# A change to a kernel

A Trainium2 kernel in raw Bass. Each change is traced through the code before it is run; then its result is given, and at the end why.

## The inputs

From the reference program:

~~~python
D_MODEL = 1024
BATCH = 1
SEQ = 128
DEPTH = 2
DEC_BATCH = 1
DEC_SEQ = 512
PAST_LEN = 128
GRID_W = 64
EPS = 1e-6
ROPE_BASE = 10000.0
Q_BLOCK = 128
N_BRANCH = 4
BRANCH_W = D_MODEL // 4
NA_HEADS = 4
NA_HEAD_DIM = 64
NA_KH = 8
NA_KW = 16
MLA_HEADS = 4
MLA_NOPE = 64
MLA_ROPE = 32
MLA_V = 64
MLA_Q_RANK = 384
MLA_KV_RANK = 256
DF_HEADS = 4
DF_HD = 32
DF_V = 64
SSM_HEADS = 4
SSM_P = 64
SSM_GROUPS = 2
SSM_N = 64
SSM_CONV = 3
SSM_CHUNK = 128
SSM_CONV_DIM = SSM_HEADS * SSM_P + 2 * SSM_GROUPS * SSM_N
N_EXPERTS = 16
EXPERT_FF = 1024
CAP_FACTOR = 2
IN_WIDTHS = (NA_HEADS * NA_HEAD_DIM, NA_HEADS * NA_HEAD_DIM, NA_HEADS * NA_HEAD_DIM,
             MLA_Q_RANK, MLA_KV_RANK, MLA_ROPE,
             DF_HEADS * 2 * DF_HD, DF_HEADS * 2 * DF_HD, DF_HEADS * DF_V,
             SSM_HEADS * SSM_P, SSM_HEADS * SSM_P, SSM_GROUPS * SSM_N, SSM_GROUPS * SSM_N, 2 * SSM_HEADS,
             N_BRANCH * D_MODEL)
IN_WIDTH = sum(IN_WIDTHS)
~~~

The reference program's inputs, by name, type and shape:

~~~text
x_prompt: float32 [1, 128, 1024]
x_sample: float32 [1, 512, 1024]
cache_na_k: float32 [1, 2, 128, 4, 64]
cache_na_v: float32 [1, 2, 128, 4, 64]
cache_mla_ckv: float32 [1, 2, 128, 256]
cache_mla_krope: float32 [1, 2, 128, 32]
cache_df_k: float32 [1, 2, 128, 4, 2, 32]
cache_df_v: float32 [1, 2, 128, 4, 64]
state_ssm: float32 [1, 2, 2, 4, 64, 64]
c: float32 [1, 1024]
c_ctx: float32 [1024]
mod_w: float32 [2, 1024, 6144]
mod_b: float32 [2, 6144]
norm1_g: float32 [2, 1024]
norm2_g: float32 [2, 1024]
w_in: float32 [2, 1024, 7080]
na_rel_bias: float32 [2, 4, 15, 31]
mla_q_norm_g: float32 [2, 384]
mla_kv_norm_g: float32 [2, 256]
mla_w_uq: float32 [2, 384, 384]
mla_w_ukv: float32 [2, 256, 512]
df_lambda: float32 [2, 4, 32]
df_subln_g: float32 [2, 64]
ssm_conv_w: float32 [2, 3, 512]
ssm_conv_b: float32 [2, 512]
ssm_dt_bias: float32 [2, 2, 4]
ssm_a_log: float32 [2, 2, 4]
ssm_d: float32 [2, 4]
ssm_norm_g: float32 [2, 256]
w_branch: float32 [2, 4, 256, 1024]
w_out: float32 [2, 1024, 1024]
router_w: float32 [2, 1024, 16]
exp_w_gate: float32 [2, 16, 1024, 1024]
exp_w_up: float32 [2, 16, 1024, 1024]
exp_w_down: float32 [2, 16, 1024, 1024]
final_norm_g: float32 [1024]
~~~

## The kernel

This version passes the check below. Parts that the changes do not touch are left out, as marked.

~~~python
import math
from contextlib import ExitStack, contextmanager
import numpy as np
import concourse.bass as bass
from concourse import mybir
F32 = mybir.dt.float32
F32R = mybir.dt.float32r
ALU = mybir.AluOpType
ACT = mybir.ActivationFunctionType
AXX = mybir.AxisListType.X
P = 128
D = 1024
KD = D // P
SAMPLE, PROMPT, CTX = 512, 128, 128
T = SAMPLE + PROMPT
NT = T // P
KEYS = SAMPLE + CTX + PROMPT
OWN_P = SAMPLE + CTX
DEPTH = 2
# ... lines 20 to 26 left out
SLOTS = CAP_S + CAP_P
# ... lines 28 to 35 left out
class Count:
    def __init__(self, sem):
        self.sem, self.n = sem, 0
# ... lines 39 to 42 left out
    def link(self, eng, ins):
        self.mark(ins)
        eng.wait_ge(self.sem, self.n)
class Load:
    def __init__(self, sem):
        self.sem, self.n = sem, 0
# ... lines 49 to 55 left out
def stage(nc):
    with ExitStack() as own:
        sems = []
        def sem(name):
            s = own.enter_context(nc.semaphore(name))
            sems.append(s.num)
            return s
        def sb(name, shape, dt=F32):
            return own.enter_context(nc.sbuf_tensor(name, shape, dt))
        block = ExitStack()
        b = block.enter_context(nc.Block())
# ... lines 67 to 69 left out
def layer_row(ap, layer):
    names = " ".join(f"d{i}" for i in range(len(ap.shape) - 1))
    first, rest = ("d0", names.split(" ", 1)[1] if " " in names else "")
    return ap[bass.ds(layer, 1)].rearrange(f"l {names} -> (l {first}) {rest}".strip())
def chunk_columns(vec):
    return vec.rearrange("(c p) -> p c", p=P)
# ... lines 76 to 91 left out
SX_S, SX_P = 1, SAMPLE + 3
def pcol(t):
    return t * P if t < NT - 1 else SAMPLE + 2
def build(nc, io):
    with ExitStack() as whole:
        def sb(name, shape, dt=F32):
            return whole.enter_context(nc.sbuf_tensor(name, shape, dt))
        g = {}
        g["ps"] = whole.enter_context(nc.psum_tensor("ps", [P, 8, 512], F32))
        g["cst"] = sb("cst", [P, C_END])
        g["x"] = sb("x", [P, KD, T])
        g["h"] = sb("h", [P, KD, T])
        g["vec"] = sb("vec", [P, V_END])
        g["cond"] = sb("cond", [P, KD, 2])
        g["mod"] = sb("mod", [P, 48, 2])
        g["gs1"] = sb("gs1", [P, KD, 2])
        g["gs2"] = sb("gs2", [P, KD, 2])
# ... lines 109 to 116 stand in the diff
        with nc.Fori(0, DEPTH) as layer:
            modulation(nc, io, g, layer)
            with ExitStack() as heads, ExitStack() as branches:
                in_weights = ExitStack()
                tensor(in_weights, "in_raw", IN_RAW, side="right")
                norm(nc, g, "n1", g["gs1"], g["mod"][:, 0:8, :], lambda sp: [load_in(sp, io, g, layer, i) for i in range(IN_RAW[1])])
                tensor(heads, "sx", [P, 4, SXW])
                tensor(heads, "sz", [P, 2, T])
                tensor(heads, "dtr", [P, NT, 8])
                with ExitStack() as attn:
                    tensor(attn, "kt", [P, K_N, KEYS])
                    tensor(attn, "qt", [P, 4, T])
                    tensor(attn, "v", [P, 6, 512])
                    tensor(attn, "cq", [P, 3, T])
                    projections(nc, io, g, layer)
                    in_weights.close()
                    tensor(branches, "br", [P, 4, 2, T], side="right")
                    for name, shape in (("qn", [P, 2, T]), ("qr", [P, T]), ("kn", [P, 2, KEYS]), ("mv", [P, 6, 256]),
                                        ("bias", [P, HEADS, 16, GRID_W])):
                        tensor(attn, name, shape)
                    latent_heads(nc, io, g, layer)
                    attention(nc, io, g, layer)
                tensor(branches, "merge_raw", MERGE_RAW, side="right")
                ssm(nc, io, g, layer)
                heads.close()
                merge(nc, io, g, layer)
            norm(nc, g, "n2", g["gs2"], g["mod"][:, 24:32, :])
            with ExitStack() as moe:
                tensor(moe, "expert_raw", EXPERT_RAW)
                tensor(moe, "rows", [SLOTS, NE], mybir.dt.uint32)
                tensor(moe, "weight", [SLOTS, NE])
                with ExitStack() as route:
                    for name, shape in (("htok", [P, NT, D]), ("pos", [P, NT, NE]), ("aff", [P, NT, NE])):
                        tensor(route, name, shape)
# ... lines 151 to 160 stand in the diff
    c, n = in_unit(i)
    sp.dma_start(g["in_raw"][:, i % 2, :, 0:n], layer_row(io["w_mix"], layer).rearrange("(k p) n -> p k n", p=P)[:, :, c:c + n]).then_inc(
        g["in_raw_loaded"][i % 2], 16)
GATE_UNITS, OUT_UNITS = 4 * KD // 2, KD // 2
def merge_loads(i):
    return 32 if i < GATE_UNITS else 16
def load_merge(sp, io, g, layer, i):
    raw, loaded, W = g["merge_raw"][:, i % 2], g["merge_raw_loaded"][i % 2], MERGE_RAW[3]
    if i < GATE_UNITS:
        w_gate = layer_row(io["w_in"], layer)[:, O_GATE:IN_W].rearrange("(k p) n -> p k n", p=P)
        n, c = divmod(i * W, D)
        sp.dma_start(raw[:, 0:KD], w_gate[:, :, i * W:(i + 1) * W]).then_inc(loaded, 16)
        w_branch = layer_row(io["w_branch"], layer).rearrange("n (k p) d -> n p k d", p=P)
        sp.dma_start(raw[:, KD:KD + 2], w_branch[n][:, :, c:c + W]).then_inc(loaded, 16)
    else:
        c = (i - GATE_UNITS) * W
        sp.dma_start(raw[:, 0:KD], layer_row(io["w_out"], layer).rearrange("(k p) n -> p k n", p=P)[:, :, c:c + W]).then_inc(loaded, 16)
EXPERT_UNITS = 6
def load_expert(sp, io, g, layer, e, matrix, half, slot):
    src = io[("exp_w_gate", "exp_w_up", "exp_w_down")[matrix]][bass.ds(layer, 1)]
    src = src[:, e:e + 1] if isinstance(e, int) else src[:, bass.ds(e, 1)]
    columns = slice(half * 512, (half + 1) * 512)
    sp.dma_start(g["expert_raw"][:, slot], src.rearrange("l e (k p) n -> p (l e k) n", p=P)[:, :, columns]).then_inc(
# ... lines 184 to 189 stand in the diff
            start_loads.start(sp, g["cst"][:], io["cst"])
# ... lines 191 to 202 stand in the diff
        th2 = sb("mod_tanh_gated", [P, KD, 2])
        sc = sb("mod_sc", [P, KD, 2])
# ... lines 205 to 228 stand in the diff
                    act.activation(whi[:, i % SPLIT], raw[:, n % RAW, KH * (i % 2):KH * (i % 2 + 1)], ACT.Copy).then_inc(w_hi_ready, 1)
        @block.tensor
        def _(pe):
            pe.wait_ge(silu.sem, 4)
            def columns(n):
                pe.wait_ge(rows_done, n + 1)
                for j in range(4 * n, 4 * n + 4):
                    last = pe.matmul(ps[:, 7, 2 * j:2 * j + 2], rows[:, j * P:(j + 1) * P], cst[0:4, C_PAIR:C_PAIR + 2],
                                     start=True, stop=True)
                last.then_inc(cols_done, 1)
            for n in range(NCH):
                if n >= 4:
                    pe.wait_ge(rows_done, n - 3)
                for i in (2 * n, 2 * n + 1):
                    pe.wait_ge(w_lo_ready, i + 1)
                    for kk in range(KH):
                        k = KH * (i % 2) + kk
# ... lines 246 to 250 left out
            columns(NCH - 1)
        @block.vector
        def _(v):
            v.wait_ge(tanh_done, 1)
            silu.link(v, v.scalar_tensor_tensor(out=th2[:], in0=th[:], scalar=1.0, in1=g["cond"][:], op0=ALU.add, op1=ALU.mult))
            silu.link(v, v.tensor_scalar(sc[:], th2[:], 0.5, None, ALU.mult))
            silu.link(v, v.tensor_copy(scs[:, :, 0:2], sc[:]))
            silu.link(v, v.tensor_tensor(scs[:, :, 2:4], sc[:], scs[:, :, 0:2].bitcast(F32), ALU.subtract))
# ... lines 259 to 261 left out
            for n in range(NCH):
                for i in (2 * n, 2 * n + 1):
                    v.wait_ge(w_hi_ready, i + 1)
                    v.tensor_tensor(wlo[:, i % SPLIT], raw[:, n % RAW, KH * (i % 2):KH * (i % 2 + 1)],
                                    whi[:, i % SPLIT].bitcast(F32), ALU.subtract).then_inc(w_lo_ready, 1)
                if n >= 1:
                    copy_rows(n - 1)
            copy_rows(NCH - 1)
            v.wait_ge(cols_done, NCH)
            v.wait_ge(vec_loaded, 16)
            silu.link(v, v.tensor_tensor(mod[:], ps[:, 7, 0:96].rearrange("p (a b) -> p a b", b=2),
                                         vec[:, V_MODB:V_MODB + 48].unsqueeze(2).broadcast_to([P, 48, 2]), ALU.add))
            for gs, first, gain in ((g["gs1"], 8, V_N1), (g["gs2"], 32, V_N2)):
                silu.mark(v.scalar_tensor_tensor(
                    out=gs[:], in0=mod[:, first:first + 8, :], scalar=1.0,
                    in1=vec[:, gain:gain + 8].unsqueeze(2).broadcast_to([P, KD, 2]), op0=ALU.add, op1=ALU.mult))
def norm(nc, g, name, gain, shift, fetch=None, store=None):
    ps, x, h, cst = g["ps"], g["x"], g["h"], g["cst"]
    with stage(nc) as (block, sem, sb):
# ... lines 281 to 289 left out
        def _(sp):
            if fetch:
                fetch(sp)
            if store is not None:
                for k in range(KD):
                    sp.wait_ge(h_ready, k + 1)
                    sp.dma_start(store[:, k], h[:, k]).then_inc(stored, 16)
                sp.wait_ge(stored, 16 * KD)
        @block.scalar
        def _(act):
# ... lines 300 to 305 left out
            if shift is not None:
                for k in range(KD):
                    act.wait_ge(xn_ready, k + 1)
                    act.activation(h[:, k, 0:SAMPLE], xn[:, k % 4, 0:SAMPLE], ACT.Identity,
                                   bias=shift[:, k, 0:1], scale=gain[:, k, 0:1]).then_inc(h_ready, 1)
# ... lines 311 to 340 left out
def projections(nc, io, g, layer):
    ps, h = g["ps"], g["h"]
    kt, qt, v_sb, sx, sz = g["kt"], g["qt"], g["v"], g["sx"], g["sz"]
    raw, raw_loaded = g["in_raw"], g["in_raw_loaded"]
    RAW, SPLIT, WV = 2, 2, IN_RAW[3]
# ... lines 346 to 361 left out
    with stage(nc) as (block, sem, sb):
# ... lines 363 to 366 left out
        h_hi_ready, h_lo_ready, w_hi_ready, w_lo_ready, ctx_loaded, chunk_done, copied_v, copied_a, pads = (
# ... lines 368 to 371 left out
        def _(sp):
            ctx.start(sp, kt[:, :, SAMPLE:OWN_P], layer_row(io["ctx_k"], layer))
            ctx.start(sp, v_sb[:, 4, :], layer_row(io["ctx_v"], layer))
            for i in range(RAW, NU):
                sp.wait_ge(w_lo_ready, i - RAW + 1)
# ... lines 377 to 379 left out
        def _(pe):
# ... lines 381 to 383 left out
            for i in range(FEATURE_CHUNKS):
                s, b = (i // 2) % SPLIT, 2 * (i % 4)
                cols = slice((i % 2) * P, (i % 2 + 1) * P)
                if i % 2 == 0:
                    pe.wait_ge(w_lo_ready, i // 2 + 1)
# ... lines 389 to 398 left out
            pe.wait_ge(w_lo_ready, NU)
# ... lines 400 to 432 left out
        def _(v):
            def split_lo(i):
                v.wait_ge(w_hi_ready, i + 1)
                n = width(i)
                v.tensor_tensor(wlo[:, i % SPLIT, :, 0:n], raw[:, i % RAW, :, 0:n],
                                whi[:, i % SPLIT, :, 0:n].bitcast(F32), ALU.subtract).then_inc(w_lo_ready, 1)
# ... lines 439 to 445 left out
        def _(act):
            def split_hi(i):
                act.wait_ge(raw_loaded[i % RAW], layer * (16 * NU // RAW) + 16 * (i // RAW + 1))
# ... lines 449 to 451 left out
                act.activation(whi[:, i % SPLIT, :, 0:n], raw[:, i % RAW, :, 0:n], ACT.Copy).then_inc(w_hi_ready, 1)
# ... lines 453 to 462 left out
def latent_heads(nc, io, g, layer):
    ps, cst, vec, kt, qt, cq = g["ps"], g["cst"], g["vec"], g["kt"], g["qt"], g["cq"]
    qn, qr, kn, mv = g["qn"], g["qr"], g["kn"], g["mv"]
    SPLIT = ((0, SAMPLE, 0), (SAMPLE, T, OWN_P))
    def pair(b, n=T):
        return ps[:, b:b + 2].rearrange("p a b -> p (a b)")[:, 0:n]
    with stage(nc) as (block, sem, sb):
# ... lines 470 to 482 left out
        units = []
        for c in range(3):
            dst = qn[:, c, :] if c < 2 else qr[:]
            units.append(([(dst, 0, T)], 3,
                          lambda k, c=c: wuq[:, k, c * P:(c + 1) * P], lambda k, a, z: cq[:, k, a:z], T))
        for c in range(2):
            units.append(([(kn[:, c, :], 0, KEYS)], 2,
                          lambda k, c=c: wukv[:, k, c * P:(c + 1) * P], lambda k, a, z: kt[:, K_CKV + k, a:z], KEYS))
        for t in range(6):
            units.append(([(mv[:, t, :], 0, 256)], 2,
                          lambda k, t=t: kt[:, K_CKV + k, t * P:(t + 1) * P], lambda k, a, z: wukv[:, k, 256 + a:256 + z], 256))
        NU = len(units)
# ... lines 495 to 497 left out
        def _(sp):
            sp.dma_start(g["bias"][:], layer_row(io["bias"], layer)).then_inc(bias_loaded, 16)
            up.start(sp, wuq[:], layer_row(io["w_uq"], layer).rearrange("(k p) n -> p k n", p=P))
            up.start(sp, wukv[:], layer_row(io["w_ukv"], layer).rearrange("(k p) n -> p k n", p=P))
            sp.wait_ge(normed.sem, 1 + 3 + 4)
            sp.dma_start(layer_row(io["new_k"], layer), kt[:, :, OWN_P:KEYS]).then_inc(out_done, 16)
            sp.dma_start(layer_row(io["new_v"], layer), g["v"][:, 5, :]).then_inc(out_done, 16)
# ... lines 505 to 512 left out
        def _(act):
# ... lines 514 to 521 left out
            for i in range(NU):
                act.wait_ge(up_done, i + 1)
                for dst, a, z in units[i][0]:
                    act.activation(dst, pair(2 * (i % 3), z), ACT.Copy).then_inc(up_copied, 1)
        @block.tensor
        def _(pe):
# ... lines 528 to 544 left out
            for i, (dsts, nk, lhs, rhs, n) in enumerate(units):
# ... lines 546 to 557 left out
        def _(v):
# ... lines 559 to 574 left out
            normed.link(v, v.reciprocal(rstd[:], rstd[:]))
            for c in range(3):
                normed.mark(v.scalar_tensor_tensor(out=cq[:, c, :], in0=cq[:, c, :], scalar=vec[:, V_QG + c:V_QG + c + 1],
                                                   in1=rstd[:, 0, :], op0=ALU.mult, op1=ALU.mult))
            for c in range(2):
                for a, z, ka in SPLIT:
                    dst = kt[:, K_CKV + c, ka:ka + z - a]
                    normed.mark(v.scalar_tensor_tensor(out=dst, in0=dst, scalar=vec[:, V_KVG + c:V_KVG + c + 1],
# ... lines 583 to 585 left out
def attention(nc, io, g, layer):
    ps, cst, vec, kt, qt, br = g["ps"], g["cst"], g["vec"], g["kt"], g["qt"], g["br"]
    qn, qr, kn, mv, vv, bias = g["qn"], g["qr"], g["kn"], g["mv"], g["v"], g["bias"]
    NA, MLA, DF = range(3)
    units = []
    for branch in (NA, MLA, DF):
        for hd in range(HEADS):
            lo, c = 64 * (hd % 2), hd // 2
            for t in range(NT):
                for comp in range(2 if branch == DF else 1):
                    if branch == NA:
                        parts = [(qt[lo:lo + 64, c, :], kt[lo:lo + 64, K_NA + c, :])]
                    elif branch == MLA:
                        parts = [(qn[lo:lo + 64, c, :], kn[lo:lo + 64, c, :]),
                                 (qr[32 * hd:32 * hd + 32, :], kt[32 * hd:32 * hd + 32, K_KR, :])]
                    else:
                        d0 = lo + 32 * comp
                        parts = [(qt[d0:d0 + 32, 2 + c, :], kt[d0:d0 + 32, K_DF + c, :])]
                    vals = mv[:, :, 64 * hd:64 * hd + 64] if branch == MLA else \
                        vv[:, :, (256 if branch == DF else 0) + 64 * hd:(256 if branch == DF else 0) + 64 * hd + 64]
                    units.append(dict(branch=branch, hd=hd, t=t, comp=comp, parts=parts, vals=vals,
                                      scale=(64 ** -0.5, 96 ** -0.5, 32 ** -0.5)[branch],
                                      biased=branch == NA and t < NT - 1,
                                      last=branch != DF or comp == 1,
                                      keys=(0, OWN_P) if t < NT - 1 else (OWN_P, KEYS)))
    NU = len(units)
    outs, n = [], 0
    for u in units:
        outs.append(n)
        n += u["last"]
    NO = n
    def scores(u, n):
        return ps[:, 2 * (u % 2):2 * (u % 2) + 2].rearrange("p a b -> p (a b)")[:, 0:n]
    def out_place(u):
        x = units[u]
        lo = 64 * (x["hd"] % 2)
        return (br[lo:lo + 64, x["branch"], x["hd"] // 2, x["t"] * P:(x["t"] + 1) * P],
                ps[lo:lo + 64, 6 + outs[u] % 2, 0:P])
    with stage(nc) as (block, sem, sb):
        biased = sb("biased_scores", [P, 2, OWN_P])
        prob = sb("prob", [P, 3, OWN_P])
        pt = sb("prob_turned", [P, 2, OWN_P])
        mx = sb("row_max", [P, 2])
        nm = sb("neg_max", [P, 2])
        rowsum = sb("row_sum", [P, 3])
        rec = sb("row_rec", [P, 3])
        lp = sb("lam_prod", [P, 2, 32])
        ls = sb("lam_sum", [P, 2])
        le = sb("lam_exp", [P, 2])
        ld = sb("lam_diff", [P, 1])
        neglam = sb("neg_lam", [P, 1])
        sub = sb("sub_gain", [P, 1])
        dsq = sb("df_sq", [P, 2, T])
        dms = sb("df_ms", [P, 2, T])
        droot = sb("df_root", [P, 2, T])
        (lam_sum_ready, lam_exp_ready, scores_done, neg_max_ready, exp_done, prob_ready,
         turned, turned_copied, out_done, out_copied, df_sq_ready, df_sums_done, df_ms_ready, df_root_ready) = (
            sem(n) for n in ("lam_sum_ready", "lam_exp_ready", "scores_done",
                             "neg_max_ready", "exp_done", "prob_ready", "prob_turned_done", "turned_copied", "out_done",
                             "out_copied", "df_sq_ready", "df_sums_done", "df_ms_ready", "df_root_ready"))
        chain = Count(sem("attention_vector_chain"))
        @block.tensor
        def _(pe):
            def score(u):
                x = units[u]
                if u >= 2:
                    pe.wait_ge(exp_done, u - 1)
                k0, k1 = x["keys"]
                for a in range(k0, k1, 512):
                    z = min(a + 512, k1)
                    dst = scores(u, z - k0)[:, a - k0:z - k0]
                    for i, (q, k) in enumerate(x["parts"]):
                        last = pe.matmul(dst, q[:, x["t"] * P:(x["t"] + 1) * P], k[:, a:z],
                                         start=(i == 0), stop=(i == len(x["parts"]) - 1))
                last.then_inc(scores_done, 1)
            def turn(u):
                x = units[u]
                pe.wait_ge(prob_ready, u + 1)
                if outs[u] >= 1:
                    pe.wait_ge(turned_copied, outs[u])
                for b in range((x["keys"][1] - x["keys"][0]) // P):
                    last = pe.transpose(ps[:, 4:6].rearrange("p a b -> p (a b)")[:, b * P:(b + 1) * P],
                                        prob[:, u % 3, b * P:(b + 1) * P], cst[:, C_ID:C_ID + P])
                last.then_inc(turned, 1)
            def values(u):
                x = units[u]
# ... lines 672 to 679 left out
            for i in range(NU + 3):
                if i < NU:
                    score(i)
                if 2 <= i < NU + 2 and units[i - 2]["last"]:
                    turn(i - 2)
                if i >= 3 and units[i - 3]["last"]:
# ... lines 686 to 692 left out
        def _(act):
            act.wait_ge(lam_sum_ready, 1)
            act.activation(le[:], ls[:], ACT.Exp).then_inc(lam_exp_ready, 1)
            for i in range(NU + 2):
                if i < NU:
                    x = units[i]
                    n = x["keys"][1] - x["keys"][0]
                    act.wait_ge(neg_max_ready, i + 1)
                    if i >= 3 and units[i - 3]["last"]:
                        act.wait_ge(turned, outs[i - 3] + 1)
                    elif i >= 3:
                        act.wait_ge(prob_ready, i - 1)
                    src = biased[:, i % 2, 0:n] if x["biased"] else scores(i, n)
                    act.activation(prob[:, i % 3, 0:n], src, ACT.Exp, bias=nm[:, i % 2:i % 2 + 1],
                                   scale=1.0 if x["biased"] else x["scale"],
                                   accum_out=rowsum[:, i % 3:i % 3 + 1]).then_inc(exp_done, 1)
                if i >= 2 and units[i - 2]["last"]:
                    u = i - 2
                    n = units[u]["keys"][1] - units[u]["keys"][0]
# ... lines 712 to 721 left out
        def _(v):
            lam = vec[:, V_LAM:V_LAM + 128].rearrange("p (a b d) -> p a b d", a=2, b=2)
            chain.link(v, v.tensor_tensor(lp[:], lam[:, :, 0, :], lam[:, :, 1, :], ALU.mult))
            v.tensor_reduce(ls[:], lp[:], AXX, ALU.add).then_inc(lam_sum_ready, 1)
            chain.mark(v.tensor_scalar(sub[:], vec[:, V_SUB:V_SUB + 1], vec[:, V_LI + 1:V_LI + 2], None, ALU.mult))
            v.wait_ge(lam_exp_ready, 1)
            chain.link(v, v.tensor_tensor(ld[:], le[:, 1:2], le[:, 0:1], ALU.subtract))
            chain.link(v, v.tensor_tensor(neglam[:], ld[:], vec[:, V_LI:V_LI + 1], ALU.subtract))
            def maximum(u):
                x = units[u]
                n = x["keys"][1] - x["keys"][0]
                v.wait_ge(scores_done, u + 1)
                if u >= 2:
                    v.wait_ge(exp_done, u - 1)
                src = scores(u, n)
                if x["biased"]:
                    off = 7 - 2 * x["t"]
                    chain.mark(v.scalar_tensor_tensor(
                        out=biased[:, u % 2, 0:SAMPLE], in0=src[:, 0:SAMPLE], scalar=x["scale"],
                        in1=bias[:, x["hd"], off:off + ROWS, :].rearrange("p a b -> p (a b)"), op0=ALU.mult, op1=ALU.add))
                    chain.link(v, v.tensor_scalar(biased[:, u % 2, SAMPLE:n], src[:, SAMPLE:n], x["scale"], None, ALU.mult))
                    src = biased[:, u % 2, 0:n]
                chain.link(v, v.tensor_reduce(mx[:, u % 2:u % 2 + 1], src, AXX, ALU.max))
                v.tensor_scalar(nm[:, u % 2:u % 2 + 1], mx[:, u % 2:u % 2 + 1], -1.0 if x["biased"] else -x["scale"],
                                None, ALU.mult).then_inc(neg_max_ready, 1)
            def normalise(u):
                x = units[u]
                n = x["keys"][1] - x["keys"][0]
                v.wait_ge(exp_done, u + 1)
                r = rec[:, u % 3:u % 3 + 1]
                chain.link(v, v.reciprocal(r, rowsum[:, u % 3:u % 3 + 1]))
                if x["comp"] == 1:
                    chain.link(v, v.tensor_tensor(r, r, neglam[:, 0:1], ALU.mult))
                    v.wait_ge(prob_ready, u)
                    v.scalar_tensor_tensor(out=prob[:, u % 3, 0:n], in0=prob[:, u % 3, 0:n], scalar=r, in1=prob[:, (u - 1) % 3, 0:n],
                                           op0=ALU.mult, op1=ALU.add).then_inc(prob_ready, 1)
                else:
                    v.tensor_scalar(prob[:, u % 3, 0:n], prob[:, u % 3, 0:n], r, None, ALU.mult).then_inc(prob_ready, 1)
            def copy_out(u):
                if units[u]["last"]:
                    v.wait_ge(out_done, outs[u] + 1)
                    dst, src = out_place(u)
                    v.tensor_copy(dst, src).then_inc(out_copied, 1)
# ... lines 765 to 775 left out
            chain.link(v, v.reciprocal(droot[:], droot[:]))
            chain.mark(v.scalar_tensor_tensor(out=br[:, DF], in0=br[:, DF], scalar=sub[:, 0:1], in1=droot[:],
                                              op0=ALU.mult, op1=ALU.mult))
def ssm(nc, io, g, layer):
    ps, cst, vec, sx, sz, br = g["ps"], g["cst"], g["vec"], g["sx"], g["sz"], g["br"]
# ... lines 781 to 783 left out
    with stage(nc) as (block, sem, sb):
# ... lines 785 to 808 left out
        chain = Count(sem("ssm_vector_chain"))
# ... lines 810 to 816 left out
        def _(sp):
            sp.dma_start(state[:, 0], layer_row(io["state"], layer)).then_inc(state_loaded, 16)
# ... lines 819 to 821 left out
            sp.dma_start(layer_row(io["new_state"], layer), state[:, 1]).then_inc(state_out, 16)
            sp.wait_ge(state_out, 16)
        @block.scalar
        def _(act):
            act.activation(ea[:], vec[:, V_ALOG:V_ALOG + 8], ACT.Exp)
            act.wait_ge(dt_arg, 1)
            act.activation(dte[:], dtn[:], ACT.Exp).then_inc(dt_exp, 1)
            act.activation(thz[:], sz[:], ACT.Tanh, scale=0.5).then_inc(z_tanh, 1)
            act.wait_ge(conv_ready, 1)
            act.activation(th[:], xc[:], ACT.Tanh, scale=0.5).then_inc(conv_tanh, 1)
# ... lines 832 to 928 left out
        def _(v):
            link = lambda ins: chain.link(v, ins)
            link(v.tensor_tensor(dtu[:], g["dtr"][:], vec[:, V_DTB:V_DTB + 8].unsqueeze(1).broadcast_to([P, NT, 8]), ALU.add))
            link(v.tensor_scalar(dtn[:], dtu[:], -1.0, None, ALU.mult))
            v.tensor_tensor(dtn[:], dtu[:], dtn[:], ALU.min).then_inc(dt_arg, 1)
            for c in range(4):
                w = [vec[:, V_CW + 4 * tap + c:V_CW + 4 * tap + c + 1] for tap in range(3)]
                link(v.tensor_scalar(xc[:, c], sx[:, c, 0:CW], w[0], vec[:, V_CB + c:V_CB + c + 1], ALU.mult, ALU.add))
                link(v.scalar_tensor_tensor(out=xc[:, c], in0=sx[:, c, 1:1 + CW], scalar=w[1], in1=xc[:, c], op0=ALU.mult, op1=ALU.add))
                ins = v.scalar_tensor_tensor(out=xc[:, c], in0=sx[:, c, 2:2 + CW], scalar=w[2], in1=xc[:, c], op0=ALU.mult, op1=ALU.add)
                if c == 3:
                    ins.then_inc(conv_ready, 1)
                else:
                    chain.mark(ins)
# ... lines 943 to 945 left out
            link(v.tensor_scalar(th[:], th[:], 0.5, 0.5, ALU.mult, ALU.add))
            v.tensor_tensor(xc[:], xc[:], th[:], ALU.mult).then_inc(conv_silu, 1)
            v.wait_ge(dt_ln, 1)
            link(v.scalar_tensor_tensor(out=dt[:], in0=dtu[:], scalar=0.0, in1=dtl[:], op0=ALU.max, op1=ALU.add))
# ... lines 950 to 952 left out
            link(v.tensor_scalar(thz[:], thz[:], 0.5, 0.5, ALU.mult, ALU.add))
            link(v.tensor_tensor(sz[:], sz[:], thz[:], ALU.mult))
            v.wait_ge(conv_silu, 1)
            for c in range(2):
                for t0, t1, src in ((0, SAMPLE, 0), (SAMPLE, T, SAMPLE + 2)):
                    chain.mark(v.tensor_scalar(y[:, c, t0:t1], xc[:, c, src:src + t1 - t0],
                                               vec[:, V_SD + c:V_SD + c + 1], None, ALU.mult))
            v.wait_ge(cum_done, 1)
            cum = ps[:, 2, 0:40].rearrange("p (d a b) -> p a d b", d=2, a=NT)
            chain.mark(v.tensor_scalar(nac[:].rearrange("p a (d b) -> p a d b", d=2), cum, -1.0, None, ALU.mult))
# ... lines 963 to 968 left out
            link(v.memset(state[:, 1], 0.0))
# ... lines 970 to 981 left out
            def mixing(s):
# ... lines 983 to 985 left out
                link(v.tensor_tensor(we[:, h], we[:, h], dt[:, t, 4 * dr:4 * dr + 4], ALU.mult))
                chain.mark(v.tensor_tensor(xw[:, h], xtok[:, t, 0:256].rearrange("p (a b) -> p a b", a=4),
# ... lines 988 to 993 left out
            def update(s):
# ... lines 995 to 1001 left out
                for gr in range(2):
                    lo = 64 * gr
                    for m in range(2):
                        hd = 2 * gr + m
                        st = state[lo:lo + 64, t // 4, dr, m, :]
                        ins = v.scalar_tensor_tensor(out=st, in0=st, scalar=e0[lo:lo + 64, s % 3, hd, lc:lc + 1],
# ... lines 1008 to 1010 left out
                        else:
                            chain.mark(ins)
# ... lines 1013 to 1024 left out
            link(v.reciprocal(yroot, yroot))
            for c in range(2):
                chain.mark(v.scalar_tensor_tensor(out=br[:, 3, c, :], in0=y[:, c, :], scalar=vec[:, V_SG + c:V_SG + c + 1],
                                                  in1=yroot, op0=ALU.mult, op1=ALU.mult))
def merge(nc, io, g, layer):
    ps, x, h, br, mod = g["ps"], g["x"], g["h"], g["br"], g["mod"]
    raw, raw_loaded = g["merge_raw"], g["merge_raw_loaded"]
    RAW, SPLIT, PER = 2, 2, 2
# ... lines 1033 to 1042 left out
    with stage(nc) as (block, sem, sb):
# ... lines 1044 to 1053 left out
        (h_hi_ready, h_lo_ready, br_hi_ready, br_lo_ready, w_hi_ready, w_lo_ready, added, mix_hi_ready, mix_lo_ready,
         gate_done, proj_done, tanh_done, gated, out_done, x_added) = (
            sem("merge_" + n) for n in (
                "h_hi_ready", "h_lo_ready", "br_hi_ready", "br_lo_ready", "w_hi_ready", "w_lo_ready", "added", "mix_hi_ready",
                "mix_lo_ready", "gate_done", "proj_done", "tanh_done", "gated", "out_done", "x_added"))
        chain = Count(sem("merge_vector_chain"))
        total = sum(merge_loads(i) for i in range(0, NU, RAW))
        loaded = [sum(merge_loads(b) for b in range(i % RAW, i + 1, RAW)) for i in range(NU)]
        assert total == loaded[-1] == loaded[-2]
        def chunk_weights(split, c):
            rows = KD + 2 if c < NC else KD
            return split[:, c % SPLIT, 0:rows], raw[:, c // PER % RAW, 0:rows, (c % PER) * P:(c % PER + 1) * P]
# ... lines 1066 to 1068 left out
        def _(sp):
            for i in range(RAW, NU):
                sp.wait_ge(w_lo_ready, PER * (i - RAW + 1))
                load_merge(sp, io, g, layer, i)
        @block.tensor
        def _(pe):
# ... lines 1075 to 1078 left out
            for u, (n, d) in enumerate(chunks):
                s = u % SPLIT
                pe.wait_ge(w_lo_ready, u + 1)
# ... lines 1082 to 1099 left out
            for d in range(KD):
                s = (NC + d) % SPLIT
                pe.wait_ge(w_lo_ready, NC + d + 1)
                if d >= 4:
                    pe.wait_ge(x_added, d - 3)
                elif d >= 2:
# ... lines 1106 to 1116 left out
        def _(act):
            def split_hi(c):
                act.wait_ge(raw_loaded[c // PER % RAW], layer * total + loaded[c // PER])
# ... lines 1120 to 1122 left out
                elif last >= 0:
                    act.wait_ge(proj_done, last + 1)
                hi, src = chunk_weights(whi, c)
                act.activation(hi, src, ACT.Copy).then_inc(w_hi_ready, 1)
# ... lines 1127 to 1137 left out
            for u, (n, d) in enumerate(chunks):
# ... lines 1139 to 1141 left out
                elif u >= 3:
                    act.wait_ge(gated, u - 2)
                act.activation(halves(th[:, u % 3]), pair(2 * (u % 2)), ACT.Tanh, scale=0.5).then_inc(tanh_done, 1)
# ... lines 1145 to 1151 left out
        def _(v):
            def split_lo(c):
                v.wait_ge(w_hi_ready, c + 1)
                (lo, src), (hi, _) = chunk_weights(wlo, c), chunk_weights(whi, c)
                v.tensor_tensor(lo, src, hi.bitcast(F32), ALU.subtract).then_inc(w_lo_ready, 1)
# ... lines 1157 to 1159 left out
            chain.mark(v.tensor_scalar(half_gate[:], mod[:, 16:16 + KD, :], 0.5, None, ALU.mult))
# ... lines 1161 to 1189 left out
def router(nc, io, g, layer):
    ps, cst, h, htok, pos, aff = g["ps"], g["cst"], g["h"], g["htok"], g["pos"], g["aff"]
    with stage(nc) as (block, sem, sb):
# ... lines 1193 to 1205 left out
        rw_loaded, rows_done, rows_copied, logits_done, tok_turned, tok_copied, arg_ready, exp_done, aff_ready, aff_turned, slot_ready, slot_turned = (
            sem("router_" + n) for n in ("w_loaded", "rows_done", "rows_copied", "logits_done", "tok_turned", "tok_copied", "arg_ready", "exp_done",
                                         "aff_ready", "aff_turned", "slot_ready", "slot_turned"))
        zero_ready, rows_out = sem("zero_ready"), sem("rows_out")
        chain = Count(sem("router_vector_chain"))
        @block.sync
        def _(sp):
            sp.dma_start(rw[:], layer_row(io["router_w"], layer).rearrange("(k p) n -> p k n", p=P)).then_inc(rw_loaded, 16)
# ... lines 1214 to 1256 left out
        def _(act):
            act.wait_ge(arg_ready, 1)
            act.activation(e[:], e[:], ACT.Exp).then_inc(exp_done, 1)
# ... lines 1260 to 1264 left out
        def _(v):
            link = lambda ins: chain.link(v, ins)
            logits = ps[:, 6, 0:NT * NE].rearrange("p (a b) -> p a b", a=NT)
            chain.mark(v.memset(ones[:], 1.0))
# ... lines 1269 to 1271 left out
            link(v.tensor_reduce(mx[:], logits, AXX, ALU.max))
            v.tensor_tensor(e[:], logits, mx[:].unsqueeze(2).broadcast_to([P, NT, NE]), ALU.subtract).then_inc(arg_ready, 1)
            v.wait_ge(exp_done, 1)
            link(v.tensor_reduce(su[:], e[:], AXX, ALU.add))
            link(v.reciprocal(rc[:], su[:]))
            v.tensor_tensor(aff[:, :, 0:NE], e[:], rc[:].unsqueeze(2).broadcast_to([P, NT, NE]), ALU.mult).then_inc(aff_ready, 1)
            v.wait_ge(aff_turned, 1)
            link(v.tensor_copy(left[:], ps[0:NE, 4:6].rearrange("p a b -> p (a b)")[:, 0:T]))
            for a, z, cap, off in ((0, SAMPLE, CAP_S, 0.0), (SAMPLE, T, CAP_P, float(CAP_S))):
                for _r in range(cap // 8):
                    link(v.max(out=top[:], in_=left[:, a:z]))
                    link(v.match_replace(out=left[:, a:z], in_to_replace=top[:], in_values=left[:, a:z], imm_value=-1.0))
                link(v.tensor_scalar(chosen[:, a:z], left[:, a:z], 0.0, None, ALU.is_lt))
                link(v.tensor_tensor_scan(cum[:, a:z], ones[:, a:z], chosen[:, a:z], 0.0, ALU.mult, ALU.add))
                link(v.scalar_tensor_tensor(out=slot[:, a:z], in0=cum[:, a:z], scalar=off, in1=chosen[:, a:z],
# ... lines 1287 to 1289 left out
            chain.mark(v.tensor_copy(pos[:, :, 0:NE], ps[:, 7, 0:NT * NE].rearrange("p (a b) -> p a b", a=NT)))
class LoopCount:
    def __init__(self, sem, i, per, base=0):
        self.sem, self.i, self.per, self.base, self.n = sem, i, per, base, 0
# ... lines 1294 to 1296 left out
    def link(self, eng, ins):
        self.mark(ins)
        eng.wait_ge(self.sem, self.i * self.per + (self.base + self.n))
# ... lines 1300 to 1332 left out
def experts(nc, io, g, layer):
    ps, cst, rows, weight = (g[n] for n in ("ps", "cst", "rows", "weight"))
    RAW, SPLIT, KH = EXPERT_RAW[1], 4, KD // 2
# ... lines 1336 to 1338 left out
    raw, raw_loaded = g["expert_raw"], g["expert_raw_loaded"]
# ... lines 1340 to 1347 left out
    with stage(nc) as (block, sem, sb):
        whi = sb("w_hi", [P, SPLIT, KH, 512], F32R)
        wlo = sb("w_lo", [P, SPLIT, KH, 512], F32R)
# ... lines 1351 to 1354 left out
        place = g["h"][0:SLOTS].rearrange("p a b -> p (a b)")
        xe = place[:, 0:2 * D].rearrange("p (a b) -> p a b", a=2)
        ye = place[:, 2 * D:4 * D].rearrange("p (a b) -> p a b", a=2)
        hid = place[:, 4 * D:4 * D + FF]
# ... lines 1359 to 1371 left out
        def _(sp):
            def load(e, matrix, half, slot):
                load_expert(sp, io, g, layer, e, matrix, half, slot)
            def expert(e, q, j, before_last, last_one):
                if last_one:
                    return
                for u in range(UNITS):
                    sp.wait_ge(lo_ready, halves(e, u + 1))
                    slot = part(j, u) % RAW
                    if u < NEXT0:
                        load(e, DOWN, u, slot)
                    elif u < DOWN0:
                        load(e + 1, UP, u - NEXT0, slot)
                    elif before_last:
# ... lines 1386 to 1393 left out
        def _(pool):
            def gather(e):
                pool.indirect_dma_start(out=xe[:, e % 2, :], out_offset=None, in_=io["tok_rows"],
                                        in_offset=bass.IndirectOffsetOnAxis(rows[:, e:e + 1], 0)).then_inc(xe_loaded[e % 2], 16)
# ... lines 1398 to 1400 left out
            for e in range(NE):
# ... lines 1402 to 1405 left out
                pool.indirect_dma_start(out=io["sum_rows"], out_offset=bass.IndirectOffsetOnAxis(rows[:, e:e + 1], 0),
# ... lines 1407 to 1410 left out
        def _(pe):
# ... lines 1412 to 1417 left out
            def unit(e, j, u, bank, hi, lo):
                for kh in range(2):
                    s = (2 * part(j, u) + kh) % SPLIT
                    pe.wait_ge(lo_ready, halves(e, u) + (kh + 1))
                    for k in range(KH * kh, KH * kh + KH):
                        w = k % KH
# ... lines 1424 to 1458 left out
        def _(act):
            def split_hi(e, q, j, u):
                i = part(j, u)
                act.wait_ge(raw_loaded[i % RAW], layer * (16 * NE * UNITS // RAW) + (q * (16 * 2 * UNITS // RAW) + 16 * (i // RAW + 1)))
                for kh in range(2):
                    act.wait_ge(split_free, halves(e, u) + (kh + 1))
                    act.activation(whi[:, (2 * i + kh) % SPLIT], raw[:, i % RAW, KH * kh:KH * kh + KH], ACT.Copy).then_inc(hi_ready, 1)
# ... lines 1466 to 1468 left out
            def gate(multiplied):
                act.wait_ge(split_free, multiplied + SPLIT)
                act.activation(hid, pair(0, SLOTS, FF), ACT.Tanh, scale=0.5).then_inc(gate_tanh, 1)
            def expert(e, q, j, before_last, last_one):
# ... lines 1473 to 1488 left out
                act.activation(ye[:, j, :], pair(6, SLOTS, D), ACT.Copy, scale=weight[:, bass.ds(e, 1)] if not isinstance(e, int)
# ... lines 1490 to 1502 left out
        def _(v):
            def split_lo(e, j, u):
                i = part(j, u)
                for kh in range(2):
                    s = (2 * i + kh) % SPLIT
                    v.wait_ge(hi_ready, halves(e, u) + (kh + 1))
                    v.tensor_tensor(wlo[:, s], raw[:, i % RAW, KH * kh:KH * kh + KH], whi[:, s].bitcast(F32),
# ... lines 1510 to 1527 left out
                v.wait_ge(hhi_ready, e + 1)
                v.tensor_tensor(hlo[:].rearrange("p (a b) c -> p a (b c)", a=2), turned(6),
                                hhi[:].bitcast(F32).rearrange("p (a b) c -> p a (b c)", a=2), ALU.subtract).then_inc(hlo_ready, 1)
                if not last_one:
                    split_lo(e, j, DOWN0 + 1)
                    gate(e + 2)
                    split_lo(e, j, UNITS)
                    split_lo(e, j, UNITS + 1)
                    if before_last:
                        split_lo(e, j, UNITS + 2)
                        split_lo(e, j, UNITS + 3)
                    else:
                        tokens_lo(e + 3, j)
            for u in range(-LEAD, 0):
                split_lo(0, 0, u)
            tokens_lo(1, 0)
            split_lo(0, 0, UP0)
            split_lo(0, 0, UP0 + 1)
# ... lines 1546 to 1554 stand in the diff
        @block.sync
# ... lines 1556 to 1561 stand in the diff
                pe.wait_ge(loaded[t], 16)
                if t >= 4:
                    pe.wait_ge(x_added, t - 3)
                for k in range(KD):
                    last = pe.transpose(ps[:, 2 * (t % 4) + k // 4, (k % 4) * P:(k % 4 + 1) * P],
                                        tok[:, t, k * P:(k + 1) * P], cst[:, C_ID:C_ID + P])
                last.then_inc(tok_turned, 1)
        @block.vector
        def _(v):
            for t in range(NT):
                grp = int(t == NT - 1)
                v.wait_ge(tok_turned, t + 1)
                for k in range(KD):
                    dst = x[:, k, t * P:(t + 1) * P]
                    last = v.scalar_tensor_tensor(out=dst, in0=ps[:, 2 * (t % 4) + k // 4, (k % 4) * P:(k % 4 + 1) * P],
# ... lines 1577 to 1583 stand in the diff
    c[:, C_ID:C_ID + P] = i == j
    c[:, C_LE:C_LE + P] = i <= j
    c[:, C_GE:C_GE + P] = i >= j
    c[:, C_ROT:C_ROT + P] = np.where((i == j + 1) & (j % 2 == 0), -1.0, 0.0) + np.where((i == j - 1) & (j % 2 == 1), 1.0, 0.0)
    c[:, C_BLK:C_BLK + P] = i // 64 == j // 64
    c[:, C_ONE:C_ONE + P] = 1.0
    c[:, C_SLOT:C_SLOT + SLOTS] = np.arange(SLOTS)
    col, kc = np.arange(P)[:, None] % GRID_W, np.arange(GRID_W)[None, :]
    start = np.clip(col - 8, 0, GRID_W - 16)
    c[:, C_WIN:C_WIN + GRID_W] = np.where((kc >= start) & (kc < start + 16), 0.0, -1e30)
    quarter = ROPE // 4
    inv = (10000.0 ** (-np.arange(quarter, dtype=np.float32) / quarter)).astype(np.float32)
    f = (np.arange(P) % ROPE) // 2
    tok = np.arange(SAMPLE)
    at = np.where(f[:, None] < quarter, (tok // GRID_W)[None, :], (tok % GRID_W)[None, :]).astype(np.float32)
    angle = at * inv[f % quarter][:, None]
    c[:, C_COS:C_COS + SAMPLE] = np.cos(angle)
# ... lines 1601 to 1604 left out
def lay_out(a):
    L = DEPTH
# ... lines 1607 to 1616 left out
    o["fin"] = a["final_norm_g"].reshape(KD, P).T
    lam_init = np.array([[0.8 - 0.6 * math.exp(-0.3 * i), 1.0 - (0.8 - 0.6 * math.exp(-0.3 * i))] for i in range(L)], np.float32)
    cw = a["ssm_conv_w"].reshape(L, 3, 4, P).transpose(0, 3, 1, 2).reshape(L, P, 12)
    o["vec"] = np.concatenate([
# ... lines 1621 to 1635 left out
    for i in range(L):
        rows.append(np.concatenate([
# ... lines 1638 to 1649 left out
    for n in ("mod_w", "w_in", "w_out", "w_branch", "router_w", "exp_w_gate", "exp_w_up", "exp_w_down"):
        o[n] = a[n]
    return {n: np.ascontiguousarray(v) for n, v in o.items()}
OUTS = {"y": (P, KD, T), "new_k": (DEPTH, P, K_N, PROMPT), "new_v": (DEPTH, PROMPT, 512), "new_state": (DEPTH, P, 2, 2, 64)}
def collect(r):
    y, nk, nv, ns = (np.asarray(r[f"out_{n}"]) for n in OUTS)
    L = DEPTH
# ... lines 1657 to 1668 left out
    io = {n: nc.dram_tensor(f"in_{n}", a.shape, mybir.dt.from_np(a.dtype), kind="ExternalInput").ap() for n, a in arrays.items()}
    for n, shape in OUTS.items():
        io[n] = nc.dram_tensor(f"out_{n}", shape, F32, kind="ExternalOutput").ap()
    for n in ("tok_rows", "sum_rows"):
        io[n] = nc.dram_tensor(n, (T, D), F32).ap()
# ... lines 1674 to 1676 left out
~~~

## The check

Each version is built for the chip and then run in the instruction-level simulator with its race detector on. The run must end, and the outputs must be finite and agree with the reference within bounds. A version can fail by a data race, a semaphore race, a deadlock, NaN or inf, wrong values, a read of memory that it has not written, or a refusal by the build. The simulator fills memory that was never written with NaN and refuses most reads of bytes that still belong to an earlier tile.

## Change 1, to the kernel above

~~~diff
--- before.py
+++ after.py
@@ -109,8 +109,10 @@
         g["fin"] = sb("fin", [P, KD])
         g["xe_loaded"] = [whole.enter_context(nc.semaphore(f"xe_loaded{i}")) for i in range(2)]
         g["rows_added"] = whole.enter_context(nc.semaphore("rows_added"))
-        for name in ("in_raw_loaded", "merge_raw_loaded", "expert_raw_loaded"):
-            g[name] = [whole.enter_context(nc.semaphore(f"{name}{i}")) for i in range(4 if name[0] == "e" else 2)]
+        for name, slots in (("mod_raw_loaded", 4), ("in_raw_loaded", 2), ("merge_raw_loaded", 2), ("expert_raw_loaded", 4)):
+            g[name] = [whole.enter_context(nc.semaphore(f"{name}{i}")) for i in range(slots)]
+        with nc.sbuf_tensor("mod_raw", MOD_RAW, F32) as place:
+            g["mod_raw"] = place
         def tensor(scope, name, shape, dt=F32, side=None):
             g[name] = scope.enter_context(nc.sbuf_tensor(name, shape, dt, side=side))
         begin(nc, io, g)
@@ -151,10 +153,15 @@
                     router(nc, io, g, layer)
                     choose(nc, io, g)
                 experts(nc, io, g, layer)
-            add_experts(nc, io, g)
+            add_experts(nc, io, g, layer)
         finish(nc, io, g)
+MOD_RAW = [P, 4, KD, 512]
 IN_RAW, MERGE_RAW, EXPERT_RAW = [P, 2, KD, 2 * P + 4], [P, 2, KD + 2, 2 * P], [P, 4, KD, 512]
 FEATURE_UNITS = FEATURE_CHUNKS // 2
+def load_mod(sp, io, g, layer, n):
+    src = io["mod_w"][bass.ds(layer, 1)] if not isinstance(layer, int) else io["mod_w"][layer:layer + 1]
+    sp.dma_start(g["mod_raw"][:, n % 4], src.rearrange("l (k p) n -> p (l k) n", p=P)[:, :, n * 512:(n + 1) * 512]).then_inc(
+        g["mod_raw_loaded"][n % 4], 16)
 def in_unit(i):
     return (i * 2 * P, 2 * P) if i < FEATURE_UNITS else (M_V + (i - FEATURE_UNITS) * IN_RAW[3], IN_RAW[3])
 def load_in(sp, io, g, layer, i):
@@ -184,6 +191,7 @@
         g["expert_raw_loaded"][slot], 16)
 def begin(nc, io, g):
     with stage(nc) as (block, sem, sb):
+        sb("mod_raw_begin", MOD_RAW)
         start_loads = Load(sem("start_loads"))
         @block.sync
         def _(sp):
@@ -191,12 +199,15 @@
             start_loads.start(sp, g["x"][:], io["x"])
             start_loads.start(sp, g["cond"][:], io["cond"])
             start_loads.start(sp, g["fin"][:], io["fin"])
+            for n in range(MOD_RAW[1]):
+                load_mod(sp, io, g, 0, n)
             sp.wait_ge(start_loads.sem, start_loads.total)
 def modulation(nc, io, g, layer):
     ps, vec, mod, cst = g["ps"], g["vec"], g["mod"], g["cst"]
-    NCH, RAW, SPLIT, KH = 12, 4, 4, KD // 2
+    raw, raw_loaded = g["mod_raw"], g["mod_raw_loaded"]
+    NCH, RAW, SPLIT, KH = 12, MOD_RAW[1], 4, KD // 2
     with stage(nc) as (block, sem, sb):
-        raw = sb("mod_w_raw", [P, RAW, KD, 512])
+        sb("mod_raw_place", MOD_RAW)
         whi = sb("mod_w_hi", [P, SPLIT, KH, 512], F32R)
         wlo = sb("mod_w_lo", [P, SPLIT, KH, 512], F32R)
         th = sb("mod_tanh", [P, KD, 2])
@@ -205,24 +216,20 @@
         scs = sb("mod_sc_split", [P, KD, 4], F32R)
         rows = sb("mod_rows", [4, NCH * 512])
         vec_loaded = sem("vec_loaded")
-        w_loaded = [sem(f"mod_w_loaded{i}") for i in range(RAW)]
         w_hi_ready, w_lo_ready, half_done, tanh_done, rows_done, cols_done = (
             sem(n) for n in ("mod_w_hi_ready", "mod_w_lo_ready", "mod_half_done", "mod_tanh_done", "mod_rows_done", "mod_cols_done"))
         silu = Count(sem("mod_silu"))
-        src = layer_row(io["mod_w"], layer).rearrange("(k p) n -> p k n", p=P)
         @block.sync
         def _(sp):
-            for n in range(NCH):
-                if n >= RAW:
-                    sp.wait_ge(w_lo_ready, 2 * (n - RAW + 1))
-                sp.dma_start(raw[:, n % RAW], src[:, :, n * 512:(n + 1) * 512]).then_inc(w_loaded[n % RAW], 16)
-                if n == 0:
-                    sp.dma_start(vec[:], layer_row(io["vec"], layer)).then_inc(vec_loaded, 16)
+            sp.dma_start(vec[:], layer_row(io["vec"], layer)).then_inc(vec_loaded, 16)
+            for n in range(RAW, NCH):
+                sp.wait_ge(w_lo_ready, 2 * (n - RAW + 1))
+                load_mod(sp, io, g, layer, n)
         @block.scalar
         def _(act):
             act.activation(th[:], g["cond"][:], ACT.Tanh, scale=0.5).then_inc(tanh_done, 1)
             for n in range(NCH):
-                act.wait_ge(w_loaded[n % RAW], 16 * (n // RAW + 1))
+                act.wait_ge(raw_loaded[n % RAW], layer * (16 * NCH // RAW) + 16 * (n // RAW + 1))
                 for i in (2 * n, 2 * n + 1):
                     if i >= SPLIT:
                         act.wait_ge(half_done, i - SPLIT + 1)
@@ -1546,9 +1553,10 @@
             gate(1)
             tokens_lo(2, 1)
             each_pair(v, expert)
-def add_experts(nc, io, g):
+def add_experts(nc, io, g, layer):
     ps, cst, x, mod = g["ps"], g["cst"], g["x"], g["mod"]
     with stage(nc) as (block, sem, sb):
+        sb("mod_raw_end", MOD_RAW)
         tok = sb("sum_tok", [P, NT, D])
         loaded = [sem(f"sum_loaded{t}") for t in range(NT)]
         tok_turned, x_added = sem("sum_turned"), sem("sum_added")
@@ -1556,6 +1564,8 @@
         def _(sp):
             for t in range(NT):
                 sp.dma_start(tok[:, t, :], io["sum_rows"][t * P:(t + 1) * P, :]).then_inc(loaded[t], 16)
+            for n in range(MOD_RAW[1]):
+                load_mod(sp, io, g, (layer + 1) % DEPTH, n)
         @block.tensor
         def _(pe):
             for t in range(NT):
@@ -1577,7 +1587,10 @@
                                                   scalar=mod[:, 40 + k, grp:grp + 1], in1=dst, op0=ALU.mult, op1=ALU.add)
                 last.then_inc(x_added, 1)
 def finish(nc, io, g):
-    norm(nc, g, "nf", g["fin"], None, store=io["y"])
+    def wait_mod(sp):
+        for n in range(MOD_RAW[1]):
+            sp.wait_ge(g["mod_raw_loaded"][n], 16 * (DEPTH * 3 + 1))
+    norm(nc, g, "nf", g["fin"], None, fetch=wait_mod, store=io["y"])
 def constants():
     c = np.zeros((P, C_END), np.float32)
     i, j = np.arange(P)[:, None], np.arange(P)[None, :]
~~~

### Trace

1. The hunks, in order.
 - build: a loop over (name, slots) makes `mod_raw_loaded` (4 semaphores) beside the old lists. A `with nc.sbuf_tensor("mod_raw", MOD_RAW, F32)` records `g["mod_raw"]` and closes at once.
 - build, loop body: `add_experts` gains `layer`. `MOD_RAW = [P, 4, KD, 512]` and `load_mod` are new; each load increments `mod_raw_loaded[n % 4]` by 16.
 - begin: `mod_raw_begin` is reserved and loads 0..3 of layer 0 are issued.
 - modulation: `raw` becomes `g["mod_raw"]`, and `mod_raw_place` is reserved first. The local `w_loaded` goes. Sync loads vec, then chunks 4..11. The ScalarE wait now carries a layer term.
 - add_experts: `mod_raw_end` is reserved. Sync issues loads 0..3 of layer `(layer + 1) % DEPTH`.
 - finish: `wait_mod` is passed as `fetch` to the last norm.

2. Address of `mod_raw`. It is taken after `cst`, `x`, `h`, ... `fin`, which stay open in `whole`, and is then released. Its bytes per partition are 4 * 8 * 512 * 4 = 65536. Later scoped left-side tensors start from the same base. In `begin`, `modulation` and `add_experts` the first `sb` in the stage has shape MOD_RAW, and no left-side scope such as `moe` or `attn` is open there. Each placeholder therefore covers exactly those bytes, and other scratch of these three stages lies beyond.

3. Counts on `mod_raw_loaded`. For layer 0, n = 0 the wait is 0 * 48 + 16 = 16, which begin's load supplies. For n = 4 it is 32, supplied by the first trip of sync in modulation. For n = 11 (slot 3) it is 16 * 3 = 48. For layer 1, n = 0 it is 48 + 16 = 64, supplied by add_experts of layer 0. For n = 11 it is 96. After layer 1, add_experts brings each slot to 112, and `16 * (DEPTH * 3 + 1)` = 112. Every wait can be met.

4. Can two loads on one semaphore be in flight together, so that partial increments mix? Load n = 4 waits `w_lo_ready` >= 2. That needs VectorE to have handled halves 0 and 1, which needs `w_hi_ready` 1 and 2, and those follow ScalarE's wait for 16. The middle load n = 7 waits for 8, after halves 6 and 7 of slot 3. The last, n = 11, waits for 16, after halves 14 and 15 of chunk 7. add_experts' load follows all of modulation. One load per slot semaphore is outstanding, which meets the Trainium skill's rule on DMA counts from its DMA page.

5. The same chain protects the raw slot. `wlo` reads `raw` last, with `then_inc(w_lo_ready, 1)`, and ScalarE's read of that half is earlier. The overwrite is closed by `sp.wait_ge(w_lo_ready, 2 * (n - RAW + 1))`.

6. Removed waits. Begin still waits for `start_loads.total`; cst, x, cond and fin are covered. `vec_loaded` still gets 16 before VectorE's `v.wait_ge(vec_loaded, 16)`. Moving vec ahead of the weight loads changes no reader.

7. add_experts writes bytes that experts used (`expert_raw`, `rows`, `weight` and stage scratch lie in that region). Those tensors are closed before the stage opens. The stage's closing lines are left out, but compute accesses of the preceding block are separated by the block end on which the rest of the kernel already depends, and expert loads are consumed inside experts. `tok` needs 5 * 1024 * 4 = 20480 bytes after the 64 KiB, well inside the partition.

8. Indexing. `(layer + 1) % DEPTH` with a loop index goes to `bass.ds(layer, 1)`; with the integer 0 the slice `[0:1]` is used. Both give `[1, 1024, 6144]`, rearranged to `[128, 8, 6144]`, sliced to `[128, 8, 512]`, matching `g["mod_raw"][:, n % 4]`. Whether the index expression takes `%` is not shown.

9. Layer 0 to layer 1: the four loads issued by add_experts may be in flight when its block ends, since nothing there waits for them. The next stage is modulation, whose `mod_raw_place` keeps its scratch off those bytes, and ScalarE reads only after waits 64, 64, 64, 64. This crossing closes.

10. Layer 1 to finish: the same four loads (now of layer 0, values unused) are issued, 4 * 2 MiB = 8 MiB behind 2.5 MiB of `sum_rows`. At the roughly 436 GB/s ceiling in the Trainium skill's DMA page, 8 MiB takes about 19 µs. VectorE's `x_added` needs only the `loaded[t]` semaphores of the token loads, so the block may end with these loads outstanding.

11. The next stage is `norm(nc, g, "nf", ...)`. Does it reserve MOD_RAW? No placeholder is added there, and `norm` is not in the diff. Its `stage` opens from the same base, with all other left scopes closed, and `sb` in `stage` passes no side. Its scratch, among it `xn`, therefore begins in the 64 KiB the DMAs still write. If `xn` is four rows of T it takes 4 * 640 * 4 = 10240 bytes; it would take over 54 KiB of earlier scratch to push it outside, and that earlier scratch would itself be inside.

12. Does `wait_mod` close it? It is called as `if fetch: fetch(sp)` in the sync body of the norm's own block. It holds only the sync queue. The printed ScalarE body waits for `xn_ready` only if `shift` is not None, and nothing printed makes the squaring engine or VectorE wait for sync. The engines run independent streams, as the Trainium skill's architecture overview says. The squares need only x, which is ready at stage entry.

13. For the norm at n1 the same `fetch` hook is safe, because `in_raw` is placed with `side="right"`, away from the scratch. That property does not hold for `mod_raw`. The lines of norm that allocate and square are left out, but an ordering on `mod_raw_loaded` inside them would have to name a semaphore that did not exist before this diff.

14. Weighing. The layer counts and slot reuse close. The unordered pair in the final norm is DMA writes to `mod_raw` against writes and reads of the norm's scratch at the same addresses, and it is met on every schedule because the ordering edge is missing. Overwritten scratch could also spoil y, but the race detector would meet the conflicting accesses first. The forecast is a data race in finish; what could overturn it is only a left-out line in norm or stage that holds all engines for these DMAs.

Verdict before the run: it fails with a data race (chance of passing: 10 in 100).

### Result

The version failed with a data race.

~~~text
RaceCondition: Single-core race (core 0)
WRITE(nf_sq) without proper synchronization with prior op WRITE(mod_raw) that updates mod_raw_loaded0 to 112, but this WRITE only waited on mod_raw_loaded0 >= 96. The prior op is SDMA packets on HWDGE queue of SP (qSPDynamicHW) engines 0,1,2,3,4,5,6,7,8,9,10,11,12,13,14,15 (#368 on engine 0).
Prior Instruction I-11060 :  SP DMACopy out=[dt.float32@mod_raw_set:[[16384, 128], [512, 8], [1, 512]], R64[SP_bcreg0_lo:SP_bcreg0_hi]] in=[dt.float32@in_mod_w_set:R[SP_tmp_11058][[6144, 128], [786432, 8], [1, 512]], R64[SP_bcreg0_lo:SP_bcreg0_hi]] queue=qSPDynamicHW mode=Copy oob_is_err=True cce_op=AluOpType.bypass single_packet=False ant_dge_precooked=True  update:S[mod_raw_loaded0]+=16
Current Instruction I-11233 : ACT Activation out=[dt.float32@nf_sq_set:[[2560, 128], [1, 640]]] in=[dt.float32@x_set:[[5120, 128], [1, 640]], 0, 1, 0] func=ActivationFunctionType.Square  update:S[nf_sq_ready]++1
~~~

## Trying a fix

Steps 10 to 12 found it. ScalarE's Square writes `nf_sq` over `mod_raw` while the SP load raising `mod_raw_loaded0` to 112 is unfinished; ScalarE had waited only for 96. `wait_mod` holds SP alone. The norm in `finish` needs its scratch off those 64 KiB.

~~~diff
--- before.py
+++ after.py
@@ -1591,5 +1591,6 @@
         for n in range(MOD_RAW[1]):
             sp.wait_ge(g["mod_raw_loaded"][n], 16 * (DEPTH * 3 + 1))
-    norm(nc, g, "nf", g["fin"], None, fetch=wait_mod, store=io["y"])
+    with nc.sbuf_tensor("mod_raw_finish", MOD_RAW, F32):
+        norm(nc, g, "nf", g["fin"], None, fetch=wait_mod, store=io["y"])
 def constants():
     c = np.zeros((P, C_END), np.float32)
~~~

The placeholder opens with the left-side scopes closed, so it takes the base of `mod_raw`, and all of the norm's scratch lies beyond it. `wait_mod` then only has to drain the four loads to 112 before the end, which it does. The new risk is space: 65536 bytes plus the norm's scratch, likely less than `modulation` already holds with its placeholder, `whi`, `wlo` and `rows`. A hidden fault after this point is possible but unlikely. Chance of passing: 92 in 100.

The patched version passed the check.

The run confirms that the check passes with the norm's scratch off the 64 KiB; it was not run on a chip. The patch cures the fault and gives up no prefetch and no overlap. Its cost is that MOD_RAW stays reserved during the last norm. The forecast's space comparison guessed at left-out allocations of `norm`; the build shows that they fit, not which stage holds more.

## Why change 1 failed

The rule that decides the case, that a wait on one engine does not by itself order another, follows from the architecture page of the Trainium skill. Before the change `mod_w_raw` lived in `modulation`'s own stage and each load into it was consumed there, so no load of `mod_w` crossed into another stage.

On a chip nothing orders the two writes either: a late weight packet could replace squares before they are summed, giving a wrong `y`. Whether it would on a given run depends on timing; not run.

The trace in hindsight. The forecast was right. Step 11 decided it, finding no reservation of MOD_RAW in the final norm, and step 12 showed that `wait_mod` holds only sync.

Step 11 rested on left-out allocation lines and guessed at `xn`; the message names `nf_sq` instead. The doubt about hidden ordering in `norm`, left open in step 14, is settled by the message. Step 8 left `%` on the loop index open; the build accepted it.

Step 7 leaned on the unprinted end of `stage`; the message reports no fault there, and the patched version, which leaves those lines alone, passed.

One figure in step 11 is loose: past 54 KiB of earlier scratch only the end of a 10240-byte `xn` would leave the 64 KiB, and putting it wholly outside takes 64 KiB; the conclusion does not rest on it.

To carry over. When a buffer is closed and re-reserved stage by stage so that a DMA can cross a stage boundary, check that every stage open while the load may be in flight keeps its own tensors off those bytes, or that each access it makes there is ordered after the load's completion; a wait on the sync queue alone does not order ScalarE.
